# A change to a kernel

A Trainium2 kernel in Tile. Each change is traced through the code before it is run; then its result is given, and at the end why.

## The inputs

From the reference program:

~~~python
D_MODEL = 1024
BATCH = 1
SEQ = 256
DEPTH = 2
A_HEADS = 4
A_KEY_DIM = 128
A_VAL_DIM = 128
A_KEY_WIDTH = A_HEADS * A_KEY_DIM
A_WIDTH = A_HEADS * A_VAL_DIM
HGRN_CHUNK = 64
B_WIDTH = D_MODEL - A_WIDTH
B_BLOCKS = 8
B_BLOCK_DIM = B_WIDTH // B_BLOCKS
B_CONV = 4
RG_C = 8.0
C_HEADS = 16
C_HEAD_DIM = D_MODEL // C_HEADS
Q_BLOCK = 128
D_FF = 2816
FFN_CONV = 3
EPS = 1e-6
N_EVEN = (DEPTH + 1) // 2
N_ODD = DEPTH // 2
EVEN_SIZES = (A_KEY_WIDTH, A_KEY_WIDTH, A_WIDTH, A_WIDTH, B_WIDTH, B_WIDTH)
EVEN_IN = sum(EVEN_SIZES)
ODD_SIZES = (D_MODEL, D_MODEL, D_MODEL, C_HEADS)
ODD_IN = sum(ODD_SIZES)
N_MIXERS = 2
N_EVEN_2 = (DEPTH + 1) // 2
N_ODD_2 = DEPTH // 2
MLA_HEADS = 16
QK_NOPE = 64
QK_ROPE = 32
V_DIM = 64
Q_LORA = 384
KV_LORA = 256
MLA_IN = Q_LORA + KV_LORA + QK_ROPE
ROPE_THETA = 10000.0
NEG_INF = -1e30
S5_GROUP = 16
S5_GROUPS = D_MODEL // S5_GROUP
S5_STATE = 64
DT_MIN = 0.001
DT_MAX = 0.1
N_EXPERTS = 8
TOP_K = 2
D_FF_EXPERT = 3584
def setup_inputs(seed=0):
    out = dict(first_inputs(seed))
    for name, value in second_inputs(seed + 1).items():
        if name != "x":
            out[name + "_2"] = value
    return out
def setup_inputs(seed=0):
    import zlib
    import numpy as np
    out = dict(_drawn_inputs(seed))
    spreads = {}
    factors = {'hgrn_lb_logits': 4.924,
     'rg_ba': 8.0,
     'rg_bx': 8.0,
     'ffn_conv_b': 3.364,
     'mix_norm_2': 2.893,
     'mla_q_norm_2': 8.0,
     'mla_kv_norm_2': 5.224,
     's5_lambda_re_2': 64.0,
     's5_lambda_im_2': 26.824,
     's5_log_dt_2': 39.2,
     's5_b_re_2': 59.384,
     's5_b_im_2': 50.248,
     's5_c_re_2': 29.936,
     's5_c_im_2': 51.24,
     'ffn_norm_2': 3.825}
    for name, (base, spread) in spreads.items():
        noise = np.random.default_rng([zlib.crc32(name.encode()), seed]).standard_normal(out[name].shape)
        drawn = base * np.exp(spread * noise) if base else spread * noise
        out[name] = __import__('jax').numpy.asarray(drawn.astype(out[name].dtype))
    for name, factor in factors.items():
        out[name] = (out[name] * factor).astype(out[name].dtype)
    return out
~~~

## The kernel

This version passes the check below. Parts that the changes do not touch are left out, as marked.

~~~python
import math
from contextlib import ExitStack
import numpy as np
import concourse.bass as bass
import concourse.bacc as _bacc
import concourse.tile as tile
from concourse import mybir
from concourse.bass_utils import run_bass_kernel_spmd
F32 = mybir.dt.float32
F32R = mybir.dt.float32r
BF16 = mybir.dt.bfloat16
I32 = mybir.dt.int32
U32 = mybir.dt.uint32
AF = mybir.ActivationFunctionType
ALU = mybir.AluOpType
AX = mybir.AxisListType
PSUM = bass.MemoryType.PSUM
P = 128
T = 256
D = 1024
KC = D // P
DFF = 2816
NFF = DFF // P
EPS = 1e-6
SL = 4
RAWS = 5
RAWN = 3
UNIT = (3, 4, 5)
WARM = 14
SN = T // SL
BIG = -1.0e30
# ... lines 32 to 34 left out
TWO_PI = float(np.float32(2 * math.pi))
def _parts(v, n):
    out = []
    for _ in range(n):
        m, e = math.frexp(v)
        p = math.ldexp(math.floor(m * 4096), e - 12)
        out.append(p)
        v -= p
    return out
INV2PI_PARTS = _parts(1 / (2 * math.pi), 4)
def _cols(v):
    v = np.asarray(v)
    return v.reshape(-1, P).T
class _Pack:
    def __init__(self):
        self.parts, self.at, self.n = [], {}, 0
    def add(self, name, a):
        a = np.ascontiguousarray(a)
        assert a.shape[0] == P and a.ndim == 2, (name, a.shape)
        self.at[name] = (self.n, a.shape[1])
        self.n += a.shape[1]
        self.parts.append(a)
    def array(self):
        return np.ascontiguousarray(np.concatenate(self.parts, axis=1))
def _kpc(w, c):
    k, n = w.shape
    return np.ascontiguousarray(w.reshape(k // P, P, n // c, c).transpose(2, 1, 0, 3))
def _rows(w, kk):
    k, n = w.shape
    return np.ascontiguousarray(w.reshape(k // (P * kk), kk, P, n).transpose(0, 2, 1, 3))
def _pairs(a, b):
    k, n = a.shape
    w = np.stack([a.reshape(k // P, P, n // P, P), b.reshape(k // P, P, n // P, P)], axis=3)
    return np.ascontiguousarray(w.transpose(2, 1, 0, 3, 4))
def _blockdiag(w):
    out = np.zeros((P, 4, P), w.dtype)
    for b in range(8):
        r = (b % 2) * 64
        out[r : r + 64, b // 2, r : r + 64] = w[b]
    return out
def layout(I):
# ... lines 76 to 100 left out
    pk.add("s5d", _cols(I["s5_d_2"][0].reshape(-1)))
    half = lambda a: a.reshape(32, P).T
    o["s5p"] = np.ascontiguousarray(
        np.stack(
            [
                half(I["s5_lambda_re_2"][0]),
                half(I["s5_lambda_im_2"][0]),
                half(np.broadcast_to(I["s5_log_dt_2"][0][:, None], (64, 64))),
            ],
            axis=1,
# ... lines 111 to 120 left out
    cst.add("invf", np.tile(inv.astype(np.float32), (P, 1)))
    cst.add("gmask", (ar[:, None] // 16 == ar[None, :] // 16).astype(np.float32))
    cst.add("before", (ar[:, None] < ar[None, :]).astype(np.float32))
    cst.add("iota", np.tile(ar.astype(np.float32), (P, 1)))
    o["cst"] = cst.array()
    w = I["even_w_in"][0]
    order = [w[:, s * 512 : (s + 1) * 512] for s in (1, 0, 2, 3, 4, 5)]
    o["w_ev"] = _kpc(np.concatenate(order, axis=1), 256)
    o["bd"] = np.ascontiguousarray(np.concatenate([_blockdiag(I["rg_wa"][0]), _blockdiag(I["rg_wx"][0])], axis=1))
    o["w_eo"] = _rows(I["even_w_out"][0], 2)
# ... lines 131 to 167 left out
    o["w_rt"] = np.ascontiguousarray(I["moe_w_router_2"][0].reshape(KC, P, 8).transpose(1, 0, 2))
    gu = np.empty((8, 7, 2, 2, P, 4, 512), np.float32)
    for t, n in enumerate(("moe_w_gate_2", "moe_w_up_2")):
        gu[:, :, t] = I[n][0].reshape(8, 2, 4, P, 7, 512).transpose(0, 4, 1, 3, 2, 5)
    o["w_me"] = gu
    o["w_md"] = np.ascontiguousarray(I["moe_w_down_2"][0].reshape(8, 14, 2, P, D).transpose(0, 1, 3, 2, 4))
    o["mgn"] = I["ffn_norm_2"][1].reshape(1, D)
    o["fng"] = I["final_norm_2"].reshape(1, D)
    return o, pk.at, cst.at
class _Pieces:
    def __init__(self, tiles, per):
        self.tiles, self.per = tiles, per
    def __getitem__(self, ix):
        p, k, *rest = ix
        return self.tiles[k // self.per][(p, k % self.per, *rest)]
class Normed:
    def __init__(self, net, gain):
        self.gain, self.rb = gain, None
        if gain is not None:
            self.hi, self.lo = net.xpair("h")
        self.sums = net.sums()
    def __getitem__(self, n):
        return (self.hi, self.lo)[n]
    def __iter__(self):
        return iter((self.hi, self.lo))
class Net:
    def __init__(self, ctx, tc, i, out, pk_at, cst_at, dbg):
        self.tc, self.nc, self.i, self.out, self.dbg = tc, tc.nc, i, out, dbg
        self.pk_at, self.cst_at = pk_at, cst_at
        nc = self.nc
        pool = lambda name, bufs, **k: ctx.enter_context(tc.tile_pool(name=name, bufs=bufs, **k))
        self.cp = pool("cp", 1)
        self.raws = [pool("raw", 3)]
        self.turn_no = 0
        self.whi = pool("whi", 4)
        self.wlo = pool("wlo", 4)
        self.tmp = pool("tmp", 2)
        self.ps_acc = pool("ps_acc", 4, space=PSUM)
        self.ps_g = pool("ps_g", 2, space=PSUM)
        self.ps_m = pool("ps_m", 2, space=PSUM)
        self.n = 0
        self.ones = self.cp.tile([P, P], F32, name="ones")
        nc.vector.memset(self.ones, 1.0)
        self.eps = self.cp.tile([P, 1], F32, name="eps")
        nc.vector.memset(self.eps, EPS)
        self.cstt = self.cp.tile(list(i["cst"].shape), F32, name="cstt")
        self.ident = self.c("ident")
        self.identb = self.cp.tile([P, P], BF16, name="identb")
        self.amask = self.cp.tile([P, P], BF16, name="amask")
    def start(self):
        nc, i = self.nc, self.i
        self.x = self.act.tile([P, KC, T], F32, name="x", bufs=1)
        self.pkt = self.act.tile(list(i["pk"].shape), F32, name="pkt", bufs=1)
        g0 = self.pk_at["ng00"][0]
        nc.sync.dma_start(self.pkt[:, g0 : g0 + KC], i["pk"][:, g0 : g0 + KC])
        self.first = self.tl(self.raws[0], "raw", [P, KC * 256])
        for q in range(4):
            nc.sync.dma_start(self.x[:, 2 * q : 2 * q + 2], i["xT"][:, 2 * q : 2 * q + 2])
            if q < 2:
                half = slice(4 * q, 4 * q + 4)
                nc.sync.dma_start(
                    self.first[:, 1024 * q : 1024 * q + 1024], i["w_ev"][0][:, half].rearrange("p a b -> p (a b)")
                )
        self.rest = [
            (self.pkt[:, g0 + KC :], i["pk"][:, g0 + KC :]),
            (self.cstt, i["cst"]),
        ]
    def c(self, name):
        a, n = self.cst_at[name]
        return self.cstt[:, a : a + n]
    def g(self, name, c=None):
        a, n = self.pk_at[name]
        return self.pkt[:, a : a + n] if c is None else self.pkt[:, a + c : a + c + 1]
    def nm(self, s):
        self.n += 1
        return "%s_%d" % (s, self.n)
    def tl(self, pool, tag, shape, dt=F32, bufs=None):
        return pool.tile(shape, dt, tag=tag, name=self.nm(tag), bufs=bufs)
    def dump(self, name, ap):
        if name in self.dbg:
            self.nc.sync.dma_start(self.dbg[name], ap)
    def mm(self, out, lhsT, rhs, start, stop):
        self.nc.tensor.matmul(out, lhsT, rhs, start=start, stop=stop)
    def weights(self, view, raw=None):
        nc = self.nc
        shape = list(view.shape)
        n = int(np.prod(shape[1:]))
        self.turn_no += 1
        pool = self.raws[self.turn_no % len(self.raws)]
        if raw is None:
            raw = self.tl(pool, "raw", [P, n])
            flat = view
            if len(shape) == 3:
                flat = view.rearrange("p a b -> p (a b)")
            elif len(shape) == 4:
                flat = view.rearrange("p a b c -> p (a b c)")
            nc.sync.dma_start(raw, flat)
        pieces = min(d for d in range(1, shape[1] + 1) if shape[1] % d == 0 and n // d <= 1024)
        his, los = [], []
        m, per = n // pieces, shape[1] // pieces
        for q in range(pieces):
            src = raw[:, q * m : (q + 1) * m]
            hi = self.tl(self.whi, "hi", [P, m], F32R)
            lo = self.tl(self.wlo, "lo", [P, m], F32R)
            self.split(hi, lo, src)
            for out, t in ((his, hi), (los, lo)):
                if len(shape) == 4:
                    t = t.rearrange("p (a b c) -> p a b c", a=per, b=shape[2])
                else:
                    t = t.rearrange("p (a b) -> p a b", a=per)
                out.append(t)
        return _Pieces(his, per), _Pieces(los, per)
    def mm3(self, out, a, b, start, stop):
        (ah, al), (bh, bl) = a, b
        self.mm(out, ah, bh, start, False)
        self.mm(out, ah, bl, False, False)
        self.mm(out, al, bh, False, stop)
    def fm_tile(self, w, x, ms, kc=KC):
        ps = self.tl(self.ps_g, "g", [P, len(ms), T])
        for n, m in enumerate(ms):
            for k in range(kc):
                self.mm3(
                    ps[:, n, :],
                    (m(w[0], k), m(w[1], k)),
                    (x[0][:, k, :], x[1][:, k, :]),
                    k == 0,
                    k == kc - 1,
                )
        return ps
    def split(self, hi, lo, src):
        self.nc.scalar.activation(hi, src, AF.Copy)
        return self.nc.vector.tensor_sub(lo, src, hi.bitcast(F32))
    def xpair(self, tag, n=KC):
        hi = self.tl(self.act, "xh", [P, n, T], F32R)
        lo = self.tl(self.act, "xl", [P, n, T], F32R)
        return hi, lo
    def newton(self, y, v, t, scale=1.0):
        nc = self.nc
        nc.vector.tensor_tensor(t, y, y, op=ALU.mult)
        nc.vector.scalar_tensor_tensor(t, t, -0.5 * scale, v, op0=ALU.mult, op1=ALU.mult)
        nc.vector.scalar_tensor_tensor(y, t, 1.5, y, op0=ALU.add, op1=ALU.mult)
    def rsqrt(self, src, width, shape):
        nc = self.nc
        v, y, t = (self.tl(self.tmp, "rs_" + n, shape) for n in "vyt")
        s = self.tl(self.tmp, "rs_s", shape, I32)
        nc.vector.tensor_scalar(v, src, 1.0 / width, EPS, op0=ALU.mult, op1=ALU.add)
        nc.vector.tensor_scalar(s, v.bitcast(I32), 1, None, op0=ALU.logical_shift_right)
        nc.vector.tensor_scalar(y.bitcast(I32), s, -1.0, 1597463007.0, op0=ALU.mult, op1=ALU.add)
        for _ in range(3):
            self.newton(y, v, t)
        return y
    def rstd(self, sums):
        y, t = (self.tl(self.act, "rs_" + n, [P, T]) for n in "yt")
        self.nc.scalar.activation(y, sums, AF.Abs_reciprocal_sqrt, scale=1.0 / D)
        self.newton(y, sums, t, 1.0 / D)
        return y
    def rsqrt_set(self, after):
        d = self.tl(self.tmp, "rsd", [P, 1])
        self.nc.scalar.activation(d, after, AF.Abs_reciprocal_sqrt, bias=self.eps, scale=0.0)
    def column(self, row, pool=None):
        ps = self.tl(self.ps_m, "m", [P, 2])
        for t in range(2):
            self.mm(ps[:, t : t + 1], row[:, t * P : (t + 1) * P], self.ident[:, 0:1], True, True)
        r = self.tl(self.tmp, "col", [P, 2])
        self.nc.vector.tensor_copy(r, ps)
        return r
    def wide(self, row, n, rows=P):
        return row[:rows].rearrange("p (o t) -> p o t", o=1).to_broadcast([rows, n, T])
    def sums(self):
        return self.tl(self.ps_m, "m", [P, T])
    def sq_tile(self):
        return self.tl(self.act, "sq", [P, 2, T], bufs=3)
    def sum_pair(self, ps, sq, first, last, eng):
        o = sq[:, 0, :]
        if first:
            self.nc.vector.scalar_tensor_tensor(o, o, D * EPS / P, sq[:, 1, :], op0=ALU.add, op1=ALU.add)
        else:
            eng.tensor_tensor(o, o, sq[:, 1, :], op=ALU.add)
        self.mm(ps, self.ones, o, first, last)
    def order(self, inst, before):
        self.tc.add_manual_dep(
            inst.ins,
            before.ins.name,
            mybir.DependencyInfo(mybir.DependencyClass.NoSync, mybir.DependencyReason.DATA),
            reason="issue order",
        )
    def feed_split(self, h, c):
        nc = self.nc
        x = self.x[:, c, :]
        hi = nc.scalar.activation(h.hi[:, c, :], x, AF.Copy, scale=self.g(h.gain, c))
        if c > 0:
            self.order(hi, h.last)
        h.last = hi
        nc.vector.scalar_tensor_tensor(
            h.lo[:, c, :], x, self.g(h.gain, c), h.hi[:, c, :].bitcast(F32), op0=ALU.mult, op1=ALU.subtract
        )
    def feed_sum(self, h, c):
        if c % 2 == 1:
            sq = self.sq_tile()
            self.nc.scalar.activation(sq, self.x[:, c - 1 : c + 1, :], AF.Square)
            self.sum_pair(h.sums, sq, c == 1, c == KC - 1, self.nc.gpsimd)
        if c == KC - 1:
            h.rb = self.rstd(h.sums)
    def feed(self, h, c):
        self.feed_split(h, c)
        self.feed_sum(h, c)
    def postnorm_add(self, acc, gain, nxt):
        with self.tc.tile_pool(name="pn", bufs=4, reuse_waits="tile") as pn, self.tc.high_priority():
            return self.postnorm_add_(pn, acc, gain, nxt)
    def postnorm_add_(self, pn, acc, gain, nxt):
# ... lines 378 to 380 left out
        def scaled(c):
            nc.scalar.activation(mg[c // 2][:, c % 2, :], acc[c // 2][:, c % 2, :], AF.Copy, scale=self.g(gain, c))
        for b in range(4):
            sq = self.sq_tile()
# ... lines 385 to 402 left out
    def acc_banks(self):
        return [self.tl(self.ps_acc, "acc", [P, 2, T]) for _ in range(4)]
    def down(self, acc, w, xs, first, last):
        order = [(kk, m) for kk in range(2) for m in range(KC)]
        if last:
            order.sort(key=lambda o: o[1] // 2)
        for kk, m in order:
            self.mm3(
                acc[m // 2][:, m % 2, :],
                tuple(t[:, kk, m * P : (m + 1) * P] for t in w),
                xs[kk],
                first and kk == 0 and m % 2 == 0,
                last and kk == 1 and m % 2 == 1,
            )
    def even_block(self):
        with self.tc.tile_pool(name="ev", bufs=1, reuse_waits="tile") as ev:
            acc = self.even_mix(ev)
        return self.postnorm_add(acc, "ng01", "ng02")
# ... lines 421 to 443 left out
        def rates():
            self.log1p(sp, z, s, s2)
            nc.vector.tensor_scalar(z, lam, -1.0, 0.0, op0=ALU.mult, op1=ALU.max)
            nc.vector.tensor_tensor(sp, sp, z, op=ALU.add)
            nc.vector.tensor_scalar(sc[:, 0, :], sp, 4.0, None, op0=ALU.mult)
            nc.vector.tensor_scalar(sc[:, 1, :], sp, -8.0, None, op0=ALU.mult)
        return bounds, rates, lb, oml, sc
    def even_mix(self, ev):
# ... lines 452 to 454 left out
        S = [P, 4, T]
        flat = lambda t: t.rearrange("p a b -> p (a b)")
        big = lambda shape=S: self.tl(ev, "e4", shape, bufs=11)
        h = Normed(self, "ng00")
# ... lines 459 to 461 left out
        for c in range(4):
            self.feed_split(h, c)
        ws = {0: self.weights(i["w_ev"][0], self.first)}
        for c in range(4, KC):
            self.feed_split(h, c)
        bd = self.tl(ev, "bd", [P, 8, P])
        nc.sync.dma_start(*self.rest[0])
        ws[1] = self.weights(i["w_ev"][1])
        for dst, src in [self.rest[1], (bd, i["bd"])]:
            nc.sync.dma_start(dst, src)
        bounds, rates, lb, oml, sc = self.even_consts()
        def fm(tile_no):
            w = ws.pop(tile_no) if tile_no in ws else self.weights(i["w_ev"][tile_no])
            return self.fm_tile(w, h, [lambda t, k, m=m: t[:, k, m * P : (m + 1) * P] for m in range(2)])
        def normed(tile_no, out):
            last = nc.vector.tensor_tensor(out, fm(tile_no), self.wide(h.rb, 2), op=ALU.mult)
            return last
# ... lines 479 to 491 left out
        for c in range(4):
            nc.vector.tensor_scalar(lg[:, c, :], lg[:, c, :], oml[:, c : c + 1], lb[:, c : c + 1], op0=ALU.mult, op1=ALU.add)
        nc.scalar.activation(k_t, lg, AF.Identity, bias=self.ones[:, 0:1], scale=-1.0)
        after = self.tc.issue_after
        for t in range(2):
            qs = q_t[:, 2 * t : 2 * t + 2, :]
# ... lines 498 to 502 left out
        nc.vector.tensor_copy(self.amask, self.c("amask"))
        with after(late.ins):
            rates()
        with after(last.ins):
            nc.scalar.activation(lg, lg, AF.Ln)
        b, eb, kd = big(), big(), big()
        nc.vector.tensor_tensor_scan(flat(b), flat(reset), flat(lg), 0.0, op0=ALU.mult, op1=ALU.add)
        nc.scalar.activation(eb, b, AF.Exp)
        b16 = flat(b).rearrange("p (c s) -> p c s", s=64)
# ... lines 512 to 515 left out
        nc.scalar.activation(b, b, AF.Exp, scale=-1.0)
# ... lines 517 to 637 left out
        th, av = big(), big()
# ... lines 639 to 644 left out
        nc.vector.scalar_tensor_tensor(th, av, 1.0, th, op0=ALU.add, op1=ALU.mult)
        nc.vector.tensor_tensor(ig, ig, th, op=ALU.mult)
# ... lines 647 to 661 left out
    def log1p(self, out, z, s, s2):
        nc = self.nc
        nc.vector.tensor_scalar(s, z, 2.0, None, op0=ALU.add)
        nc.vector.reciprocal(s, s)
        nc.vector.tensor_tensor(s, s, z, op=ALU.mult)
        nc.vector.tensor_tensor(s2, s, s, op=ALU.mult)
        nc.vector.tensor_scalar(out, s2, 2.0 / 15.0, 2.0 / 13.0, op0=ALU.mult, op1=ALU.add)
        for k in (11, 9, 7, 5, 3, 1):
            nc.vector.tensor_tensor(out, out, s2, op=ALU.mult)
            nc.vector.tensor_scalar(out, out, 2.0 / k, None, op0=ALU.add)
        nc.vector.tensor_tensor(out, out, s, op=ALU.mult)
    def ffn(self, h, w_up, w_down, act, side={}):
        i = self.i
        with self.tc.tile_pool(name="ff", bufs=2, reuse_waits="tile") as ff:
            acc = self.acc_banks()
            held = {}
            def downs(t):
                w = self.weights(i[w_down][t])
                self.down(acc, w, [held.pop(2 * t), held.pop(2 * t + 1)], t == 0, t == NFF // 2 - 1)
# ... lines 681 to 723 left out
    def swiglu(self, h, nxt, side={}):
        nc = self.nc
        def act(ff, j, ps):
            hr = self.tl(ff, "hr", [P, 2, T])
            nc.vector.tensor_tensor(hr, ps, self.wide(h.rb, 2), op=ALU.mult)
            ge = self.tl(ff, "ge", [P, T])
            nc.scalar.activation(ge, hr[:, 0, :], AF.Silu)
            nc.vector.tensor_tensor(ge, ge, hr[:, 1, :], op=ALU.mult)
            return ge
        acc = self.ffn(h, "w_su", "w_sd", act, side)
        return self.plain_add(acc, nxt)
    def plain_add(self, acc, nxt):
        with self.tc.high_priority():
            return self.plain_add_(acc, nxt)
    def plain_add_(self, acc, nxt):
        nc = self.nc
        h = Normed(self, nxt)
        for c in range(KC):
            nc.vector.tensor_tensor(self.x[:, c, :], self.x[:, c, :], acc[c // 2][:, c % 2, :], op=ALU.add)
            self.feed(h, c)
        return h
# ... lines 745 to 765 left out
    def attend_values(self, ap, vt, hd, po, p, dg):
        nc = self.nc
        pt = self.tl(self.ps_m, "m", [P, 384])
        for b, t in ((0, 0), (1, 1), (2, 1)):
            self.mm(pt[:, b * P : (b + 1) * P], p[:, b * P : (b + 1) * P], dg[:, t, :], True, True)
        pts = self.tl(ap, "pts", [P, 384])
        nc.scalar.activation(pts, pt, AF.Copy)
        r = slice(64 * (hd % 2), 64 * (hd % 2) + 64)
        self.mm(po[r, :], vt[:, 0, hd * 64 : hd * 64 + 64], pts[:, 0:256], True, False)
        self.mm(po[r, 128:256], vt[:, 1, hd * 64 : hd * 64 + 64], pts[:, 256:384], False, True)
    def attend_pairs(self, ap, qa, ka, vt, kd, o):
        held = {}
        def step(j):
            if j < KC:
                held[j] = [self.attend_probs(ap, qa, ka, kd, hd) for hd in (2 * j, 2 * j + 1)]
            if j - 1 in held:
                po = self.tl(self.ps_g, "g", [P, T])
                for b, (p, dg) in enumerate(held.pop(j - 1)):
                    self.attend_values(ap, vt, 2 * (j - 1) + b, po, p, dg)
                self.split(o[0][:, j - 1, :], o[1][:, j - 1, :], po)
        return step
    def out_proj(self, acc, name, o, t):
        w = self.weights(self.i[name][t])
        self.down(acc, w, [tuple(a[:, k, :] for a in o) for k in (2 * t, 2 * t + 1)], t == 0, t == 3)
    def fox(self, h):
        nc = self.nc
        i = self.i
        with self.tc.tile_pool(name="fx", bufs=2, reuse_waits="tile") as ap:
# ... lines 794 to 802 left out
            S = [16, T]
# ... lines 804 to 855 left out
    def rint_sub(self, out, v, t):
        nc = self.nc
        M = 12582912.0
        nc.vector.tensor_scalar(t, v, M, M, op0=ALU.add, op1=ALU.subtract)
        nc.vector.tensor_tensor(out, v, t, op=ALU.subtract)
    def turns(self, out, ang, shape, hi_terms=4, lo_terms=3):
        nc = self.nc
        mk = lambda n, dt=F32: self.tl(self.tmp, "tn" + n, shape, dt, bufs=1)
        hi, lo, v, t, f = mk("h"), mk("l"), mk("v"), mk("t"), mk("f")
        nc.vector.tensor_scalar(hi.bitcast(I32), ang.bitcast(I32), -4096, None, op0=ALU.bitwise_and)
        nc.vector.tensor_tensor(lo, ang, hi, op=ALU.subtract)
        cs = INV2PI_PARTS
        nc.vector.memset(out, 0.0)
        for src, k in [(hi, c) for c in cs[:hi_terms]] + [(lo, c) for c in cs[:lo_terms]]:
# ... lines 870 to 873 left out
    def sin_cos(self, sn, cs, trn, shape):
        nc = self.nc
        v = self.tl(self.tmp, "tnv", shape, bufs=1)
        t = self.tl(self.tmp, "tnt", shape, bufs=1)
        nc.scalar.activation(sn, trn, AF.Sin, scale=TWO_PI)
        nc.vector.tensor_scalar(v, trn, 0.25, None, op0=ALU.add)
        self.rint_sub(v, v, t)
        nc.scalar.activation(cs, v, AF.Sin, scale=TWO_PI)
    def rope_tables(self):
# ... lines 883 to 894 left out
        for f in range(2):
# ... lines 896 to 902 left out
            tab = self.act.tile([P, T], F32, name="rope%d" % f, bufs=1)
            nc.vector.tensor_copy(tab, ps)
            self.rope.append(tab)
    def rotate(self, ap, n, rows, a, b, oa, ob, scale):
        nc = self.nc
        S = [rows, n, T]
        sn, cs = (t[:rows].rearrange("p (o t) -> p o t", o=1).to_broadcast(S) for t in self.rope)
        t1 = self.tl(ap, "rt1", S, bufs=1)
        t2 = self.tl(ap, "rt2", S, bufs=1)
        nc.vector.scalar_tensor_tensor(t1, a, scale, cs, op0=ALU.mult, op1=ALU.mult)
        nc.vector.scalar_tensor_tensor(t2, b, scale, sn, op0=ALU.mult, op1=ALU.mult)
        nc.vector.tensor_tensor(oa, t1, t2, op=ALU.subtract)
        nc.vector.scalar_tensor_tensor(t1, b, scale, cs, op0=ALU.mult, op1=ALU.mult)
        nc.vector.scalar_tensor_tensor(t2, a, scale, sn, op0=ALU.mult, op1=ALU.mult)
        nc.vector.tensor_tensor(ob, t1, t2, op=ALU.add)
    def mla(self, h):
        nc = self.nc
        i = self.i
        scale = 1.0 / math.sqrt(96.0)
        with self.tc.tile_pool(name="ml", bufs=2, reuse_waits="tile") as ap:
# ... lines 923 to 1033 left out
    def acc_exp(self, out, v, shape):
# ... lines 1035 to 1037 left out
        M = 12582912.0
# ... lines 1039 to 1043 left out
        nc.scalar.activation(t, r, AF.Tanh, scale=0.5)
# ... lines 1045 to 1049 left out
    def cmul(self, outr, outi, ar, ai, br, bi, shape, pool, conj=False, im=None):
# ... lines 1051 to 1062 left out
    def s5_coeffs(self):
        nc = self.nc
        S = [P, 32]
        mk = lambda n: self.tl(self.tmp, "s5" + n, S, bufs=1)
        self.apow = self.act.tile([P, 3, 2, 32], F32, name="apow", bufs=1)
        self.gam = self.act.tile([P, 2, 32], F32, name="gam", bufs=1)
        self.kk = self.act.tile([P, 8, SL, 16], F32, name="kk", bufs=1)
        self.rho = self.act.tile([P, 32], F32, name="rho", bufs=1)
        self.turn = self.act.tile([P, 32], F32, name="turn", bufs=1)
        lr, li = self.s5p[:, 0, :], self.s5p[:, 1, :]
        dt, v, th, sc, mag = mk("dt"), mk("v"), mk("th"), self.tl(self.tmp, "s5sc", [P, 2, 32], bufs=1), mk("mag")
# ... lines 1074 to 1096 left out
        nc.vector.tensor_scalar(v, th, float(SL), None, op0=ALU.mult)
# ... lines 1098 to 1100 left out
    def s5_tables(self, pool, work):
        nc = self.nc
        S = [P, 32]
        C = self.cosn = self.tl(pool, "cosn", [P, 32, SN], bufs=1)
# ... lines 1105 to 1152 left out
        for k, dst, src in ((0, slice(2, 3), slice(3, 4)), (1, slice(0, 2), slice(2, 4))):
# ... lines 1154 to 1161 left out
        for k, dst, src in ((0, slice(1, 2), slice(0, 1)), (1, slice(2, 4), slice(0, 2)), (2, slice(4, 5), slice(0, 1))):
# ... lines 1163 to 1205 left out
    def s5_units(self, pool, cs, end=None):
        held = {}
        def unit(c):
            held[c] = self.s5_unit(pool, c)
        side = {}
        for n, c in enumerate(cs):
            side[UNIT[0] + UNIT[1] * n] = lambda c=c: unit(c)
            side[UNIT[0] + UNIT[1] * n + UNIT[2]] = lambda c=c: self.s5_unit_pe(pool, c, *held.pop(c))
        if end:
            side[19] = end
        return side
    def s5(self, h):
        nc = self.nc
        i = self.i
        with self.tc.tile_pool(name="s5", bufs=2, reuse_waits="tile") as sp:
# ... lines 1221 to 1224 left out
            def project(t):
# ... lines 1226 to 1235 left out
                U = self.tl(sp, "U", [P, 2, 4, SN])
# ... lines 1237 to 1241 left out
            def inner(c, ks, first, last):
                if "W%d" % c not in pcs:
                    W = self.tl(sp, "W", [P, SL, P], bufs=3)
# ... lines 1245 to 1254 left out
                W = pcs["W%d" % c]
# ... lines 1256 to 1262 left out
            def recur(c, U):
# ... lines 1264 to 1270 left out
                S = [P, 2, 4, SN]
# ... lines 1272 to 1278 left out
                z = self.tl(sp, "xz", S, bufs=1)
                lo, hi = slice(0, SN - 1), slice(1, SN)
                nc.gpsimd.memset(t1[:, :, :, 0:1], 0.0)
                nc.vector.tensor_tensor(t1[:, :, :, hi], pe[:, :, :, lo], cs[:, :, :, hi], op=ALU.mult)
                nc.vector.tensor_tensor(t2[:, :, :, hi], pe[:, ::-1, :, lo], sn[:, :, :, hi], op=ALU.mult)
                for ri, op in ((0, ALU.add), (1, ALU.subtract)):
                    nc.vector.tensor_tensor(t1[:, ri, :, hi], t1[:, ri, :, hi], t2[:, ri, :, hi], op=op)
                    nc.vector.tensor_tensor_scan(
                        z[:, ri].rearrange("p j n -> p (j n)"),
# ... lines 1288 to 1295 left out
                X = self.tl(sp, "X", S)
# ... lines 1297 to 1314 left out
            def finish(c):
                yg = self.tl(sp, "sg", [P, T])
                nc.scalar.activation(
                    yg.rearrange("p (n s) -> p n s", s=SL),
                    pcs[c // 2][:, c % 2, :].rearrange("p (s n) -> p n s", n=SN),
                    AF.Gelu_apprx_tanh,
                )
                self.split(yh[:, c, :], yl[:, c, :], yg)
            Us, Xs = {}, {}
            def stage(c):
                Xs[c] = recur(c, Us[c // 2])
                if c % 2 == 0:
                    for d in (c, c + 1):
                        inner(d, range(SL - 1), d == c, False)
                if c >= 1:
                    tail(c - 1)
            def tail(c):
                outer(c, Xs.pop(c))
                if c % 2 == 1:
                    for d in (c - 1, c):
                        inner(d, [SL - 1], False, d == c)
                        del pcs["W%d" % d]
                    for d in (c - 1, c):
                        finish(d)
# ... lines 1339 to 1347 left out
    def glu(self, gp, y):
        nc = self.nc
        rt = self.rt
        wr = self.tl(gp, "wr", [P, KC, 8])
        nc.gpsimd.dma_start(wr, self.i["w_rt"])
        gr = self.tl(gp, "gr", [P, D], bufs=1)
        nc.gpsimd.dma_start(gr, self.i["mgn"].to_broadcast([P, D]))
        hh = self.tl(rt, "hth", [P, 2, D], F32R)
        hl = self.tl(rt, "htl", [P, 2, D], F32R)
        xo = self.tl(rt, "xo", [P, 2, D])
        ss = self.tl(self.ps_m, "m", [P, 2])
        lp = self.tl(self.ps_acc, "acc", [8, T])
        def token_major(p):
            ps = self.tl(self.ps_acc, "acc", [P, 2, 2, P])
            for t in range(2):
                for c in range(2):
                    nc.tensor.transpose(ps[:, t, c, :], self.x[:, 2 * p + c, t * P : (t + 1) * P], self.ident)
            sl = slice(2 * p * P, 2 * p * P + 2 * P)
            ps = ps.rearrange("p t c k -> p t (c k)")
            nc.scalar.activation(xo[:, :, sl], ps, AF.Copy)
            hn = self.tl(gp, "hn", [P, 2, 2 * P], bufs=2)
            nc.vector.tensor_tensor(
                hn, xo[:, :, sl], gr[:, sl].rearrange("p (o k) -> p o k", o=1).to_broadcast([P, 2, 2 * P]), op=ALU.mult
            )
            self.split(hh[:, :, sl], hl[:, :, sl], hn)
        for j in range(KC):
            w = self.weights(self.i["w_gl"][j])
            ps = self.fm_tile(w, y, [lambda t, k, m=m: t[:, k, m, :] for m in range(2)])
            sg = self.tl(gp, "sg", [P, T], bufs=2)
            nc.scalar.activation(sg, ps[:, 1, :], AF.Sigmoid)
            nc.vector.tensor_tensor(sg, sg, ps[:, 0, :], op=ALU.mult)
            x = self.x[:, j, :]
            nc.vector.tensor_tensor(x, x, sg, op=ALU.add)
            hs = self.tl(gp, "hs", [P, T], bufs=2)
            nc.scalar.activation(hs, x, AF.Copy, scale=self.g("ffnn1", j))
            self.mm(lp, wr[:, j, :], hs, j == 0, j == KC - 1)
            sq = self.tl(gp, "sq", [P, T], bufs=2)
            nc.scalar.activation(sq, x, AF.Square)
            for t in range(2):
                self.mm(
                    ss[:, t : t + 1], sq[:, t * P : (t + 1) * P], self.ones[:, 0:1], j == 0 and t == 0, j == KC - 1 and t == 1
                )
            if j % 2 == 1:
                token_major(j // 2)
        rc = self.rsqrt(ss, D, [P, 2])
        return self.route(lp, rc, hh, hl, xo)
    def route(self, lp, rc, hh, hl, xo):
        nc = self.nc
        mp = self.rt
        lt = self.tl(mp, "lt", [8, T])
        nc.vector.tensor_copy(lt, lp)
        ps = self.tl(self.ps_g, "g", [P, 2, 8])
        for t in range(2):
            self.mm(ps[:, t, :], lt[:, t * P : (t + 1) * P], self.ident[0:8, 0:8], True, True)
        lg = self.tl(mp, "lg", [P, 2, 8])
        nc.vector.tensor_copy(lg, ps)
        S = [P, 2, 8]
        mk = lambda n, s=S: self.tl(mp, "rt" + n, s, bufs=1)
        eq, oh1, oh2, lg2 = mk("eq"), mk("o1"), mk("o2"), mk("l2")
        m, ix = mk("m", [P, 2, 2]), mk("ix", [P, 2, 1])
        io = self.c("iota")[:, 0:8].rearrange("p (t e) -> p t e", t=1).to_broadcast(S)
        def first(oh, src, n):
            nc.vector.tensor_reduce(m[:, :, n : n + 1], src, axis=AX.X, op=ALU.max)
            nc.vector.tensor_tensor(eq, src, m[:, :, n : n + 1].to_broadcast(S), op=ALU.is_lt)
            nc.vector.scalar_tensor_tensor(eq, eq, 8.0, io, op0=ALU.mult, op1=ALU.add)
            nc.vector.tensor_reduce(ix, eq, axis=AX.X, op=ALU.min)
            nc.vector.tensor_tensor(oh, io, ix.to_broadcast(S), op=ALU.is_equal)
        first(oh1, lg, 0)
        nc.vector.scalar_tensor_tensor(lg2, oh1, -3.0e38, lg, op0=ALU.mult, op1=ALU.add)
        first(oh2, lg2, 1)
        g = mk("g", [P, 2, 2])
        nc.vector.tensor_tensor(g[:, :, 1:2], m[:, :, 1:2], m[:, :, 0:1], op=ALU.subtract)
        for t in range(2):
            nc.scalar.activation(g[:, t, 1:2], g[:, t, 1:2], AF.Exp, scale=rc[:, t : t + 1])
        nc.vector.tensor_scalar(g[:, :, 0:1], g[:, :, 1:2], 1.0, None, op0=ALU.add)
        nc.vector.reciprocal(g[:, :, 0:1], g[:, :, 0:1])
# ... lines 1424 to 1439 left out
        nc.vector.tensor_reduce(cnt, ps[:, 2, :], axis=AX.X, op=ALU.max)
        cnti = self.tl(mp, "rtci", [P, 1], I32, bufs=1)
        nc.vector.tensor_copy(cnti, cnt)
        return hh, hl, xo, pos, sel, comb, cnti
    def expert_picks(self, mp, e0, base, r):
        nc = self.nc
        pos, sel = r[3:5]
        pe = self.tl(mp, "pe", [P, 2, 2, P], F32R, bufs=1)
        for e in range(2):
            rel = self.tl(mp, "rel", [P, 2, 1])
            nc.vector.tensor_scalar(rel, pos[:, :, e0 + e : e0 + e + 1], float(base), None, op0=ALU.subtract)
            for t in range(2):
                nc.vector.tensor_scalar(
                    pe[:, t, e, :], self.c("iota"), rel[:, t, :], sel[:, t, e0 + e : e0 + e + 1], op0=ALU.is_equal, op1=ALU.mult
                )
        xg = [[self.tl(mp, "xg%d" % part, [P, KC, P], F32R, bufs=3) for part in range(2)] for _ in range(2)]
        return pe, xg
    def expert_gather(self, picks, r, q):
        nc = self.nc
        pe, xg = picks
        for part, src in enumerate(r[:2]):
            ps = self.tl(self.ps_m, "m", [P, 2, 2, P])
            for c in range(2):
                cc = 2 * q + c
                for t in range(2):
                    self.mm(ps[:, c], src[:, t, cc * P : (cc + 1) * P], pe[:, t], t == 0, t == 1)
            for e in range(2):
                dst, src_ = xg[e][part][:, 2 * q : 2 * q + 2, :], ps[:, :, e, :]
                if part == 0:
                    nc.scalar.activation(dst, src_, AF.Copy)
                else:
                    nc.vector.tensor_copy(dst, src_)
    def expert_spread(self, mp, picks, e0, r):
        nc = self.nc
        comb = r[5]
        pef = picks[0].bitcast(F32)
        out = []
        for e in range(2):
# ... lines 1478 to 1480 left out
            for t in range(2):
                self.mm(ps[:, 2, 0:2], pef[:, t, e, :], comb[:, t, e0 + e, :], t == 0, t == 1)
            pet = self.tl(mp, "pet", [P, 2, P], F32R, bufs=4)
            gs = self.tl(mp, "gs", [P, 2], bufs=4)
            nc.scalar.activation(pet, ps[:, 0:2, :], AF.Copy)
            nc.vector.tensor_copy(gs, ps[:, 2, 0:2])
            out.append((picks[1][e], pet, gs))
        return out
    def expert_ffn(self, mp, e, xg, gs, hooks):
        nc = self.nc
        i = self.i
        py = [self.tl(self.ps_g, "g", [P, 512]) for _ in range(2)]
        hts = {}
        def downs(c):
            ht = hts.pop(c)
            for q in range(2):
                w = self.weights(i["w_md"][e, 2 * c + q])
                for kk in range(2):
                    f = 4 * c + 2 * q + kk
                    for n in range(2):
                        self.mm3(
                            py[n],
                            tuple(a[:, 2 * q + kk, :] for a in ht),
                            tuple(a[:, kk, 512 * n : 512 * n + 512] for a in w),
                            f == 0,
                            f == 27,
                        )
        for c in range(7):
            gu = []
            for t in range(2):
                ps = self.tl(self.ps_acc, "acc", [P, 512])
                for kh in range(2):
                    w = self.weights(i["w_me"][e, c, t, kh])
                    for k in range(4):
                        self.mm3(
                            ps,
                            tuple(a[:, 4 * kh + k, :] for a in xg),
                            tuple(a[:, k, :] for a in w),
                            kh == 0 and k == 0,
                            kh == 1 and k == 3,
                        )
                gu.append(ps)
            if c in hooks:
                hooks[c]()
            hc = self.tl(mp, "hc", [P, 512])
            nc.scalar.activation(hc, gu[0], AF.Silu, scale=gs[:, 1:2])
            nc.vector.scalar_tensor_tensor(hc, gu[1], gs[:, 1:2], hc, op0=ALU.mult, op1=ALU.mult)
            if c > 0:
                downs(c - 1)
            pt = self.tl(self.ps_m, "m", [P, 4, P])
            for b in range(4):
                nc.tensor.transpose(pt[:, b, :], hc[:, b * P : (b + 1) * P], self.ident)
            th = self.tl(mp, "th", [P, 4, P], F32R)
            tl_ = self.tl(mp, "tl", [P, 4, P], F32R)
            self.split(th, tl_, pt)
            hts[c] = (th, tl_)
        downs(6)
        return py
    def expert_gate(self, mp, py, gs):
        out = []
        for n in range(2):
            y = self.tl(mp, "hc", [P, 512])
            yh, yl = (self.tl(mp, k, [P, 512], F32R) for k in ("yh", "yl"))
            self.nc.vector.tensor_scalar(y, py[n], gs[:, 0:1], None, op0=ALU.mult)
            self.split(yh, yl, y)
            out.append((yh, yl))
        return out
    def expert_scatter(self, y, pet, xo):
        for n in range(2):
            for t in range(2):
                sl = slice(512 * n, 512 * n + 512)
                ps = self.tl(self.ps_m, "m", [P, 512])
                self.mm(ps, pet[:, t, :], y[n][0], True, False)
                self.mm(ps, pet[:, t, :], y[n][1], False, True)
                self.nc.vector.tensor_tensor(xo[:, t, sl], xo[:, t, sl], ps, op=ALU.add)
    def experts(self, mp, base, r):
        xo = r[2]
        pend = None
        queue = []
        def fetch(e0):
            picks = self.expert_picks(mp, e0, base, r)
            steps = [lambda q=q: self.expert_gather(picks, r, q) for q in range(4)]
            return steps + [lambda: queue.extend(self.expert_spread(mp, picks, e0, r))]
        for step in fetch(0):
            step()
        for e in range(8):
            hooks = {}
            if pend is not None:
                hooks[0] = lambda p=pend: self.expert_scatter(p[0], p[1], xo)
            if e % 2 == 1 and e < 7:
                for n, step in enumerate(fetch(e + 1)):
                    hooks[2 + n] = step
            xg, pet, gs = queue.pop(0)
            py = self.expert_ffn(mp, e, xg, gs, hooks)
            pend = (self.expert_gate(mp, py, gs), pet)
        self.expert_scatter(pend[0], pend[1], xo)
    def moe(self, r, out):
        nc = self.nc
        with (
            self.tc.tile_pool(name="moe", bufs=2, reuse_waits="tile") as mp,
            self.tc.tile_pool(name="rawn", bufs=RAWN, side="right", reuse_waits="tile") as rn,
        ):
            self.raws = self.raws + [rn] * RAWN
            xo, cnt = r[2], r[6]
            self.experts(mp, 0, r)
            n = nc.values_load(cnt[0:1, 0:1], min_val=0, max_val=T)
            with self.tc.If(n > P):
                self.experts(mp, P, r)
            fg = self.tl(mp, "xg0", [P, D], bufs=3)
            nc.sync.dma_start(fg, self.i["fng"].to_broadcast([P, D]))
            ss = self.tl(mp, "fss", [P, 2], bufs=1)
            for t in range(2):
                dum = self.tl(mp, "xg1", [P, D], bufs=3)
                nc.scalar.activation(dum, xo[:, t, :], AF.Square, accum_out=ss[:, t : t + 1])
            rr = self.rsqrt(ss, D, [P, 2])
            for t in range(2):
                nc.vector.scalar_tensor_tensor(xo[:, t, :], xo[:, t, :], rr[:, t : t + 1], fg, op0=ALU.mult, op1=ALU.mult)
            nc.sync.dma_start(out.rearrange("(t p) d -> p t d", p=P), xo)
def dense(ctx, n, tc, upto):
    nc = tc.nc
# ... lines 1601 to 1604 left out
    with tc.tile_pool(name="c0", bufs=1, reuse_waits="tile") as cp:
# ... lines 1606 to 1609 left out
    n.dump("xb0", n.x)
    if upto < 2:
        return
    s = n.fox(s)
    n.dump("xa1", n.x)
    if upto < 3:
        return
    with tc.tile_pool(name="s5p", bufs=1, reuse_waits="tile") as sp:
        s = n.conv_ffn(1, s, "mixn0", n.s5_units(sp, [0, 1, 2, 3]))
    n.dump("xb1", n.x)
    if upto < 4:
        return
    s = n.mla(s)
    n.dump("xc0", n.x)
    if upto < 5:
        return
    with tc.tile_pool(name="s5t", bufs=2, reuse_waits="tile") as st:
        with tc.tile_pool(name="s5p", bufs=1, reuse_waits="tile") as sp:
            s = n.swiglu(s, "mixn1", n.s5_units(sp, [4, 5, 6, 7], lambda: n.s5_tables(st, sp)))
        n.dump("xd0", n.x)
        if upto < 6:
            return
        y = n.s5(s)
    n.rt = ctx.enter_context(tc.tile_pool(name="rt", bufs=1, side="right", reuse_waits="tile"))
    rm = ctx.enter_context(tc.tile_pool(name="rawm", bufs=RAWS, side="right", reuse_waits="tile"))
    with tc.tile_pool(name="gl", bufs=2, reuse_waits="tile") as gp:
        r = n.glu(gp, y)
    n.raws = [rm] * RAWS + n.raws * 3
    n.turn_no = -1
    n.dump("xc1", n.x)
    return r
def build(tc, i, out, pk_at, cst_at, dbg=None, upto=99):
    with ExitStack() as ctx:
        n = Net(ctx, tc, i, out, pk_at, cst_at, dbg or {})
        with tc.tile_pool(name="act", bufs=2) as n.act:
            n.start()
            r = dense(ctx, n, tc, upto)
        if upto >= 7:
            n.moe(r, out)
def kernel(**I):
    I = {k: np.asarray(v) for k, v in I.items()}
    arrays, pk_at, cst_at = layout(I)
    nc = _bacc.Bacc("TRN2", target_bir_lowering=False, num_devices=1)
    ins = {
        k: nc.dram_tensor(k, list(v.shape), mybir.dt.from_np(v.dtype), kind="ExternalInput").ap() for k, v in arrays.items()
    }
    out = nc.dram_tensor("out", [T, D], F32, kind="ExternalOutput").ap()
    with tile.TileContext(nc) as tc:
        build(tc, ins, out, pk_at, cst_at)
    if not nc.is_finalized():
        nc.finalize()
    r = run_bass_kernel_spmd(nc, [arrays], core_ids=[0])
    return np.asarray(r.results[0]["out"]).reshape(1, T, D)
~~~

## The check

Each version is built for the chip and then run in the instruction-level simulator with its race detector on. The run must end, and the outputs must be finite and agree with the reference within bounds. A version can fail by a data race, a semaphore race, a deadlock, NaN or inf, wrong values, a read of memory that it has not written, or a refusal by the build. The simulator fills memory that was never written with NaN and refuses most reads of bytes that still belong to an earlier tile. Tile gives a tile its slot at its first write; tiles of one tag take their slots in the order in which the code first writes them, while other ready work may be reordered; a deadlock over slots is found when the kernel is built.

## Change 1, to the kernel above

~~~diff
--- before.py
+++ after.py
@@ -197,10 +197,9 @@
         nc = self.nc
         pool = lambda name, bufs, **k: ctx.enter_context(tc.tile_pool(name=name, bufs=bufs, **k))
         self.cp = pool("cp", 1)
-        self.raws = [pool("raw", 3)]
+        self.raws = [pool("raw", 4)]
         self.turn_no = 0
-        self.whi = pool("whi", 4)
-        self.wlo = pool("wlo", 4)
+        self.whi = pool("whi", 6)
         self.tmp = pool("tmp", 2)
         self.ps_acc = pool("ps_acc", 4, space=PSUM)
         self.ps_g = pool("ps_g", 2, space=PSUM)
@@ -220,13 +219,13 @@
         self.pkt = self.act.tile(list(i["pk"].shape), F32, name="pkt", bufs=1)
         g0 = self.pk_at["ng00"][0]
         nc.sync.dma_start(self.pkt[:, g0 : g0 + KC], i["pk"][:, g0 : g0 + KC])
-        self.first = self.tl(self.raws[0], "raw", [P, KC * 256])
+        self.first = self.tl(self.raws[0], "raw", [P, KC * 256], F32R)
         for q in range(4):
             nc.sync.dma_start(self.x[:, 2 * q : 2 * q + 2], i["xT"][:, 2 * q : 2 * q + 2])
             if q < 2:
                 half = slice(4 * q, 4 * q + 4)
                 nc.sync.dma_start(
-                    self.first[:, 1024 * q : 1024 * q + 1024], i["w_ev"][0][:, half].rearrange("p a b -> p (a b)")
+                    self.first[:, 1024 * q : 1024 * q + 1024], i["w_ev"][0][:, half].rearrange("p a b -> p (a b)").bitcast(F32R)
                 )
         self.rest = [
             (self.pkt[:, g0 + KC :], i["pk"][:, g0 + KC :]),
@@ -255,20 +254,20 @@
         self.turn_no += 1
         pool = self.raws[self.turn_no % len(self.raws)]
         if raw is None:
-            raw = self.tl(pool, "raw", [P, n])
+            raw = self.tl(pool, "raw", [P, n], F32R)
             flat = view
             if len(shape) == 3:
                 flat = view.rearrange("p a b -> p (a b)")
             elif len(shape) == 4:
                 flat = view.rearrange("p a b c -> p (a b c)")
-            nc.sync.dma_start(raw, flat)
+            nc.sync.dma_start(raw, flat.bitcast(F32R))
         pieces = min(d for d in range(1, shape[1] + 1) if shape[1] % d == 0 and n // d <= 1024)
         his, los = [], []
         m, per = n // pieces, shape[1] // pieces
         for q in range(pieces):
-            src = raw[:, q * m : (q + 1) * m]
+            lo = raw[:, q * m : (q + 1) * m]
+            src = lo.bitcast(F32)
             hi = self.tl(self.whi, "hi", [P, m], F32R)
-            lo = self.tl(self.wlo, "lo", [P, m], F32R)
             self.split(hi, lo, src)
             for out, t in ((his, hi), (los, lo)):
                 if len(shape) == 4:
@@ -1634,7 +1633,7 @@
     rm = ctx.enter_context(tc.tile_pool(name="rawm", bufs=RAWS, side="right", reuse_waits="tile"))
     with tc.tile_pool(name="gl", bufs=2, reuse_waits="tile") as gp:
         r = n.glu(gp, y)
-    n.raws = [rm] * RAWS + n.raws * 3
+    n.raws = [rm] * RAWS + n.raws * 4
     n.turn_no = -1
     n.dump("xc1", n.x)
     return r
~~~

### Trace

1. The diff, hunk by hunk.
 - `self.raws = [pool("raw", 4)]`: tag "raw" goes from 3 slots to 4.
 - `whi` goes from 4 to 6 slots; pool `wlo` (4 slots) is removed.
 - `start`: `self.first` becomes an F32R tile of `[P, 2048]`; its two DMAs take the DRAM view bitcast to F32R.
 - `weights`: `raw` is F32R, its DMA source is bitcast; `lo` is now the slice of `raw`, `src` its F32 bitcast; `split` writes `lo` in place.
 - `dense`: `n.raws * 3` becomes `n.raws * 4`.

2. Space. A raw tile is at most 2048 fp32 per partition: `w_ev` 8·256, `w_me` 4·512, `w_md` 2·1024, `first` KC·256. That is 8192 bytes. A hi or lo tile is at most 1024 fp32, 4096 bytes. Before: 3·8192 + 4·4096 + 4·4096 = 57344. After: 4·8192 + 6·4096 = 57344. The sum is equal to the byte, so no other pool meets less space. `RAWS` and `RAWN` pools keep their counts and shapes.

3. Is any remaining name `wlo` read? The printed users of the pool are only `__init__` and `weights`. Left-out functions such as `conv_ffn` and `project` cannot be inspected for it; the printed code gives weights through `self.weights` everywhere.

4. The in-place split. `nc.scalar.activation(hi, src, AF.Copy)` reads raw as F32 and writes hi as F32R. `nc.vector.tensor_sub(lo, src, hi.bitcast(F32))` reads raw and hi, and writes raw. Does the subtract overtake the ScalarE read of the same bytes? The subtract reads `hi`, which the activation writes, so it waits for the activation's completion; the write-after-read on raw is also tracked by access history. Within the subtract, output and in0 are the same addresses element for element. The Trainium skill says `tensor_tensor` reaches only 1x or 2x_1P, never the two-port mode whose second half runs ahead, and fp32 is 1x. Each element is read before its own result is written. For the same contents of raw, values equal the old lo.

5. Is `lo` legal as a matmul operand? Old lo was an F32R tile written by a VectorE subtract; the new one is a slice of an F32R tile, written by the same subtract with an F32R output. A builder check that an fp32r matmul operand has been rounded by its producer would look at writers: the DMA wrote the tile first, with F32R on both sides. The DMA is from an F32R-bitcast DRAM view into an F32R tile, so dtypes are equal. The Trainium skill states that a float32r source is read as float32, so a float32r destination always casts, and that casting is for SWDGE only, while `nc.sync` is HWDGE. Does `nc.sync.dma_start(raw, flat.bitcast(F32R))` therefore become a refused cast?

6. Following that question. The sentence applies to a DMA whose source dtype differs from its destination after float32r is read as float32: here the destination is F32R, `raw` in `weights` and `self.first` in `start`. The source AP is F32R, read as float32; the destination is F32R; by the statement this "always casts". Both the first DMA on `self.first` and every weight DMA issue from `nc.sync`. The split between SWDGE and HWDGE features is described as enforced at build time. The printed passing code offers no contrary case: every F32R tile there is written by ScalarE or VectorE, and each printed HWDGE DMA has F32 on both sides. `w_rt` and `mgn` go through `nc.gpsimd` into F32 tiles.

7. Would the bitcast avoid it? A bitcast of the source makes the two names equal, but the rule names exactly the float32r source as read as float32, so equal names do not close it. The only escape would be for the destination to be viewed as F32, and the printed `raw` and `self.first[:, ...]` carry F32R. The first such instruction is in `start`, q = 0, traced before any computation.

8. Slot order, in case the build accepts the DMA. Previously raw was released after the subtract; now it is held until the last matmul on `lo`. Full-size trip: one raw gives two hi pieces; six hi slots cover three weight tiles, four raw slots cover four. First trips: `first` takes slot 0; `ws[1]` takes slot 1; `fm(0)` consumes `ws[0]`, `fm(1)` consumes `ws[1]`, then tile 2 takes slot 2. Can hi and raw wait crosswise? Both tags are first written in code order: raw n by its DMA, hi by its activation. The matmuls of raw n need only hi and lo of n and x. Tile n+4's raw waits for tile n's matmuls, which precede it in code, so the waits point backwards.

9. Deferred uses. In `expert_ffn` `downs(c-1)` calls `weights` and consumes the tile within the same trip of the q loop, so at most one is held unconsumed. In `even_mix` two are held (`ws[0]`, `ws[1]`), four hi pieces of six. `out_proj` and `glu` consume at once. `conv_ffn` and `ffn` interiors are partly left out, but the printed `downs` consumes at once as well.

10. Pool turn. `n.raws = [rm] * 5 + [raw] * 4` gives nine entries, then `moe` appends `rn` three times for twelve. `turn_no = -1` makes the first weights call use index 0. In one cycle of 12 calls, each pool gets as many turns as slots: 5, 4, 3. Shapes are 2048 fp32 in all. Twelve slots in rotation against three hi pairs: hi limits, without a cycle. In `tc.If(n > P)` the rotation continues by code position, also sound.

11. Partial writes. `first` is written by two DMAs of 1024 columns; piece 0 covers columns 0..1023 and piece 1 the rest. Each piece's split reads bytes its DMA wrote. `raw[:, q*m:(q+1)*m]` in later trips covers the whole row because pieces·m = n.

12. Weighing. Data, ordering, slots and space all close. The remaining place is F32R as the destination of a sync-queue DMA. The skill's statement would make it a build refusal at the first DMA of `first`; against it stands that source and destination carry the same dtype by deliberate bitcast, so no conversion of bytes need be asked. The text says "always", and says the rule holds at build time, so the refusal is met before any simulated step. The forecast is that the build refuses the kernel.

Verdict before the run: the build refuses it (chance of passing: 35 in 100).

### Result

The version was refused by the build.

~~~text
ValueError: only gpsimd can initiate dmas that cast (dtypes that differ, or float32r to float32r), but attempted to cast in_=AP(tensor=DRamTensorHandle(name='w_ev', shape=VecI64([12, 128, 8, 256]), dtype=dt.float32r, base_partition=0, manual_sbuf_range=None, manual_base_name=None, donated_from=None), offset=0, ap=[[2048, 128], [1, 1024]], const_val=None, runtime_checks=(), dep_tracking_offset=None) to out=AP(tensor=Tile(name='raw_1_89', shape=VecI64([128, 2048]), dtype=dt.float32r, base_partition=0, manual_sbuf_range=None, manual_base_name=None, donated_from=None), offset=0, ap=[[2048, 128], [1, 1024]], const_val=None, runtime_checks=(), dep_tracking_offset=None)
  line 1657, in kernel: build(tc, ins, out, pk_at, cst_at)
  line 1644, in build: n.start()
  line 227, in start: nc.sync.dma_start(
~~~

## Why change 1 failed

Another version passed the same check. Against the failing version (the hunks that bear on the fault; 4 others are left out):

~~~diff
--- before.py
+++ after.py
@@ -219,13 +220,13 @@
         self.pkt = self.act.tile(list(i["pk"].shape), F32, name="pkt", bufs=1)
         g0 = self.pk_at["ng00"][0]
         nc.sync.dma_start(self.pkt[:, g0 : g0 + KC], i["pk"][:, g0 : g0 + KC])
-        self.first = self.tl(self.raws[0], "raw", [P, KC * 256], F32R)
+        self.first = self.tl(self.raws[0], "raw", [P, KC * 256])
         for q in range(4):
             nc.sync.dma_start(self.x[:, 2 * q : 2 * q + 2], i["xT"][:, 2 * q : 2 * q + 2])
             if q < 2:
                 half = slice(4 * q, 4 * q + 4)
                 nc.sync.dma_start(
-                    self.first[:, 1024 * q : 1024 * q + 1024], i["w_ev"][0][:, half].rearrange("p a b -> p (a b)").bitcast(F32R)
+                    self.first[:, 1024 * q : 1024 * q + 1024], i["w_ev"][0][:, half].rearrange("p a b -> p (a b)")
                 )
         self.rest = [
             (self.pkt[:, g0 + KC :], i["pk"][:, g0 + KC :]),
@@ -254,21 +255,21 @@
         self.turn_no += 1
         pool = self.raws[self.turn_no % len(self.raws)]
         if raw is None:
-            raw = self.tl(pool, "raw", [P, n], F32R)
+            raw = self.tl(pool, "raw", [P, n])
             flat = view
             if len(shape) == 3:
                 flat = view.rearrange("p a b -> p (a b)")
             elif len(shape) == 4:
                 flat = view.rearrange("p a b c -> p (a b c)")
-            nc.sync.dma_start(raw, flat.bitcast(F32R))
+            nc.sync.dma_start(raw, flat)
         pieces = min(d for d in range(1, shape[1] + 1) if shape[1] % d == 0 and n // d <= 1024)
         his, los = [], []
         m, per = n // pieces, shape[1] // pieces
         for q in range(pieces):
-            lo = raw[:, q * m : (q + 1) * m]
-            src = lo.bitcast(F32)
+            src = raw[:, q * m : (q + 1) * m]
             hi = self.tl(self.whi, "hi", [P, m], F32R)
-            self.split(hi, lo, src)
+            lo = self.tl(self.wlo, "lo", [P, m], F32R)
+            self.last_lo = self.split(hi, lo, src)
             for out, t in ((his, hi), (los, lo)):
                 if len(shape) == 4:
                     t = t.rearrange("p (a b c) -> p a b c", a=per, b=shape[2])
~~~

The rule is in the message: only gpsimd may start a DMA that casts, and "float32r to float32r" counts as a cast. The Trainium skill's DMA page says the same: a float32r source is read as float32, so a float32r destination always casts, and casting belongs to GpSimd.

`self.first` became an F32R tile, and its DMA took `i["w_ev"][0][:, half].rearrange("p a b -> p (a b)").bitcast(F32R)`. Both sides were then float32r. The call is `nc.sync.dma_start`, so the builder raised ValueError while `n.start()` was traced. The message shows offset 0 and `[1, 1024]`, which is q = 0, and the tile `raw_1_89`. The same pattern stands in `weights` as `nc.sync.dma_start(raw, flat.bitcast(F32R))`; the build did not reach it, so that refusal is not run, though the rule covers it equally.

The repair drops F32R from `self.first` and from `raw`, drops both bitcasts, and gives `lo` its own F32R tile from `wlo` again. Each of these sync-queue DMAs then has F32 on both sides, and the F32R tiles are written by the ScalarE copy and the VectorE subtract in `split`. That removes the cast itself and does not merely quiet the check.

On a chip. The build refuses this version, so no program exists and nothing reaches a chip.

The trace in hindsight. The forecast was right. Step 6 decided it, by reading "always casts" as covering equal names, and step 7 kept to that. Step 7 is false in two places. "The only escape would be for the destination to be viewed as F32": the message also allows gpsimd as issuer. "traced before any computation": `nc.vector.memset(self.ones, 1.0)` and the `self.eps` memset come earlier in `__init__`. The sums recount: 57344 bytes on both sides, nine and then twelve pool entries, two pieces per full tile. Step 3's "the printed code gives weights through `self.weights` everywhere" and step 6's "every weight DMA" from `nc.sync` are false too: `glu` loads `wr` from `w_rt` by `nc.gpsimd.dma_start` and uses it in a matmul directly. Steps 3 and 9 touched left-out lines, and said so; step 8 took the order of `fm(0)` and `fm(1)` from left-out lines of `even_mix`, and did not say so. The result settles step 12's doubt about equal dtypes, since the message names float32r to float32r. The in-place `lo` and the slot order of steps 4 and 8 to 10 are not run.

To carry over. When a change makes a DMA destination float32r, check which queue issues it: a sync-queue DMA with float32r on both sides is still counted as a cast, so a bitcast of the source does not make it legal.
